# A change to a kernel

A Trainium2 kernel in Tile for eight cores. Each change is traced through the code before it is run; then its result is given, and at the end why.

## The inputs

From the reference program:

~~~python
D_MODEL = 1024
BATCH = 1
SEQ = 2048
DEPTH = 1
CHUNK = 64
Q_BLOCK = 128
EPS = 1e-6
MASK_VALUE = -1e30
MIN_FORGET = 1e-6
D_MIX = D_MODEL
S5_WIDTH = D_MIX // 4
DIFF_WIDTH = 3 * D_MIX // 8
HGRN_WIDTH = D_MIX - S5_WIDTH - DIFF_WIDTH
S5_GROUP = 16
S5_GROUPS = S5_WIDTH // S5_GROUP
S5_STATE = 64
S5_DT_MIN = 1e-3
S5_DT_MAX = 1e-1
DIFF_HEADS = 6
DIFF_VDIM = DIFF_WIDTH // DIFF_HEADS
DIFF_QKDIM = DIFF_VDIM // 2
HGRN_HEADS = 6
HGRN_DIM = HGRN_WIDTH // HGRN_HEADS
D_FF = 2816
CONV_WIDTH = 3
IN_SIZES = (S5_WIDTH,
            DIFF_WIDTH, DIFF_WIDTH, DIFF_WIDTH,
            HGRN_WIDTH, HGRN_WIDTH, HGRN_WIDTH, HGRN_WIDTH)
D_IN = sum(IN_SIZES)
kernel_name = "hybrid_s5_diffattn_hgrn2_convffn"
_first_inputs = setup_float32
_narrow_inputs = setup_float32
~~~

The reference program's inputs, by name, type and shape, before any split over the cores:

~~~text
x: bfloat16 [1, 2048, 1024]
norm_mix_g: bfloat16 [1, 1024]
w_in: bfloat16 [1, 1024, 2944]
s5_lambda_re: bfloat16 [1, 16, 64]
s5_lambda_im: bfloat16 [1, 16, 64]
s5_log_step: bfloat16 [1, 16]
s5_b_re: bfloat16 [1, 16, 64, 16]
s5_b_im: bfloat16 [1, 16, 64, 16]
s5_c_re: bfloat16 [1, 16, 16, 64]
s5_c_im: bfloat16 [1, 16, 16, 64]
s5_d: bfloat16 [1, 256]
s5_w_glu: bfloat16 [1, 256, 256]
diff_lambda_q1: bfloat16 [1, 32]
diff_lambda_k1: bfloat16 [1, 32]
diff_lambda_q2: bfloat16 [1, 32]
diff_lambda_k2: bfloat16 [1, 32]
diff_subln_g: bfloat16 [1, 64]
hgrn_lb_logits: bfloat16 [1, 384]
hgrn_norm_g: bfloat16 [1, 64]
w_out: bfloat16 [1, 1024, 1024]
norm_ffn_g: bfloat16 [1, 1024]
w_up: bfloat16 [1, 1024, 2816]
w_gate: bfloat16 [1, 1024, 2816]
conv_w: bfloat16 [1, 3, 2816]
conv_b: bfloat16 [1, 2816]
w_down: bfloat16 [1, 2816, 1024]
final_norm_g: bfloat16 [1024]
~~~

## The kernel

This version passes the check below. Parts that the changes do not touch are left out, as marked.

~~~python
import math
import ml_dtypes
import numpy as np
from concourse import mybir
import concourse.bass as bass
BF = mybir.dt.bfloat16
F32 = mybir.dt.float32
I32 = mybir.dt.int32
U16 = mybir.dt.uint16
ACT = mybir.ActivationFunctionType
ALU = mybir.AluOpType
AX = mybir.AxisListType
NC = 8
D = 1024
EPS = 1e-6
H = 6
C_U, C_Q, C_K, C_V = 0, 256, 640, 1024
C_HQ, C_HF, C_HI, C_HG = 1408, 1792, 2176, 2560
KW = H * 256
VW = H * 65
VX = 2 * VW + H
NT = 22
SLOPES = [2.0 ** (-8.0 * (i + 1) / H) for i in range(H)]
LEVELS = [64, 32, 16, 8]
def bf16(v):
    import struct
    u = struct.unpack("<I", struct.pack("<f", v))[0]
# ... lines 28 to 34 stand in the diff
    p = np.arange(128)
    rm = np.zeros((NC, 128, 512), np.float32)
    f32c = np.zeros((NC, 128, 16), np.float32)
    mk = np.zeros((NC, 128, H, 128), np.float32)
    qtab = np.zeros((NC, 1, KW), np.float32)
    for c in range(NC):
        q = p % 64
        i = 8 * q + c
        j = np.arange(512)
        R = np.maximum(j[None, :] - i[:, None], 0).astype(np.float64)
        R += np.where(j[None, :] >= 64 * (q[:, None] // 8) + 64, 1e30, 0.0)
        rm[c] = R
        iq = 8 * np.arange(16) + c
        dist = np.maximum(p[:, None] - iq[None, :], 0)
        vis = (p[:, None] < 64) | (np.arange(16)[None, :] >= 8)
# ... lines 50 to 55 stand in the diff
        f32c[c, :, 0:8] = (np.arange(8) < c)[None, :]
        f32c[c, :, 8:16] = 1.0 - f32c[c, :, 0:8]
    kaug = np.ones((6, NC, H, 256), np.float32)
    t = np.arange(256)
    for c in range(NC):
        jhi, jlo = 256 * c + 128 * (t // 128), t % 128
        for rr, v in enumerate((jhi, jlo, jhi, jlo)):
            kaug[rr, c] = v
    bfs = np.zeros((128, TBW + 768), np.float32)
    bfs[:, 0:128] = np.eye(128)
    t = np.arange(128)
    for li, hf in enumerate(LEVELS):
        m = (t[None, :] // hf == p[:, None] // hf + 1) & ((p[:, None] // hf) % 2 == 0)
        bfs[:, 128 + 128 * li:256 + 128 * li] = m
    bfs[:, 640:768] = M29 * ((t[None, :] // 8 == p[:, None] // 8) & (t[None, :] >= p[:, None]))
    z = np.zeros((H, 4, 32))
    for h in range(H):
# ... lines 73 to 76 left out
        for b in (32, 96):
            bfs[b:b + 2, 768 + h] = s1
            bfs[b + 2:b + 4, 768 + h] = s2
    bfs[:, ZO:ZO + 768] = z.reshape(1, -1)
    bfs[:, 1286:1292] = bfs[:, 768:774]
    bfs[[36, 100], 1286:1292] = 0.0
    for c in range(2):
        b = 64 * c
        bfs[b:b + 32, 774 + b:774 + b + 64] = 1.0
        bfs[b:b + 32, 902 + b + 36] = 1.0
# ... lines 87 to 92 stand in the diff
    ax = ("core_a", "core_b", "hbm")
    return {
        "s5_lambda_re": (None, ax, None),
        "s5_lambda_im": (None, ax, None),
        "s5_log_step": (None, ax),
        "s5_b_re": (None, ax, None, None),
        "s5_b_im": (None, ax, None, None),
        "s5_c_re": (None, ax, None, None),
        "s5_c_im": (None, ax, None, None),
    }
def kernel(tc, ins, outs):
    nc = tc.nc
    V, A, G, T, S = nc.vector, nc.scalar, nc.gpsimd, nc.tensor, nc.sync
    groups = [list(range(NC))]
# ... lines 107 to 112 left out
    with es:
# ... lines 114 to 118 left out
        sm = es.enter_context(tc.sbuf_pool(name="sm", bufs=2))
        def p1(name, shape, dt=F32):
            return ps1.tile(shape, dt, name=name, tag="p1")
        def p2(name, shape, dt=F32):
            return ps2.tile(shape, dt, name=name, tag="p2")
        def p3(name, shape, dt=F32):
            return ps3.tile(shape, dt, name=name, tag="p3")
# ... lines 126 to 142 left out
        atp = atx.enter_context(tc.sbuf_pool(name="atp", bufs=2, side="right"))
        pin = ExitStack()
        wip = pin.enter_context(tc.sbuf_pool(name="wip", bufs=1, side="right"))
        hgt = pin.enter_context(tc.sbuf_pool(name="hgt", bufs=1, side="right"))
        xs = wip.tile([128, 2, D], BF, name="xs", tag="xs")
        tbf = cst.tile([128, TBW], BF, name="tbf")
# ... lines 149 to 152 left out
        def wtile(src, pool=None, after=None):
            t = (pool or wst).tile([128, 8, 256], BF, name="w", tag="w")
            if after is not None:
                G.tensor_copy(t[:, 0, 0:2], after)
            S.dma_start(out=t[:], in_=src)
            return t
        wi = {}
        def load_wi(j):
            n = min(256, 2944 - 256 * j)
            t = wst.tile([128, 8, 256], BF, name="w", tag="w")
            S.dma_start(out=t[:, :, 0:n], in_=w_in[0, :, 256 * j:256 * j + n].rearrange("(k p) f -> p k f", p=128))
            wi[j] = t
        for g in range(2):
            (S if g == 0 else A).dma_start(out=xc[:, g], in_=x[0, bass.ds(pid * 256 + g * 128, 128), :])
        S.dma_start(out=tbf[:], in_=bfd[:, 0:TBW])
        A.dma_start(out=rows1[0:8, :], in_=ins["norm_mix_g"][0, :].rearrange("(a b) -> a b", b=128))
# ... lines 169 to 171 left out
        A.dma_start(out=xs[:], in_=xv[bass.ds(pid, 1), :, :].rearrange("o (g p) d -> p (o g) d", p=128))
        for j in (1, 7, 8, 6, 10, 11, 9, 0):
            load_wi(j)
        sK = wip.tile([128, KW], BF, name="sK")
        sV = wip.tile([128, VX], BF, name="sV")
# ... lines 177 to 180 left out
                (V if b == 32 else G).memset(kK[b:b + 32, r:r + 2].rearrange("p r f -> p (r f)").bitcast(F32), 0.0)
        for b in (32, 96):
            G.dma_start(out=kK[b:b + 6].rearrange("p r f -> p (r f)"), in_=kaugd[:, :])
        G.dma_start(out=tf32[:], in_=f32d[bass.ds(pid, 1), :, :].rearrange("o p f -> p (o f)"))
        ident = tbf[:, 0:128]
        hm = tbf[:, 128:768].rearrange("p (l t) -> p l t", t=128)
        E1 = tbf[:, 774:902]
        Eq = tbf[:, 902:1030]
# ... lines 189 to 194 stand in the diff
        mnot = tf32[:, 8:16]
        kvv = wip.tile([128, KN], F32, name="kvv")
        G.iota(kvv[:, 0:5], [[1, 5]], base=0, channel_multiplier=0, allow_small_or_imprecise_dtypes=True)
        G.iota(kvv[:, 5:69], [[4, 64]], base=4, channel_multiplier=0, allow_small_or_imprecise_dtypes=True)
        ABx = wip.tile([128, 2, 4, 32], BF, name="ABx")
        CAx = wip.tile([128, 2, 8, 32], BF, name="CAx")
        G.memset(ABx[:], 0.0)
        G.memset(CAx[:], 0.0)
        s5p = wip.tile([128, 3], BF, name="s5p")
# ... lines 204 to 207 left out
        braw = wip.tile([128, 2, 16], BF, name="braw")
        craw = wip.tile([32, 2, 64], BF, name="craw")
# ... lines 210 to 219 left out
        T.transpose(pt[:, 0:8], rows1[0:8, :], ident[0:8, 0:8])
# ... lines 221 to 225 left out
        def rms_scale(dst, ss, n, width):
            V.tensor_scalar(ss, ss, 1.0 / width, EPS, op0=ALU.mult, op1=ALU.add)
            G.tensor_tensor(dst, ss, mhalf[:, 0:n], op=ALU.pow)
        epsc = cst.tile([128, 1], F32, name="epsc")
        V.memset(epsc[:], EPS)
        def rms_act(dst, ss, width):
            A.activation(ss, ss, ACT.Ln, scale=1.0 / width, bias=epsc[:])
            A.activation(dst, ss, ACT.Exp, scale=-0.5)
        def norm_transpose(xt, gcol, dst, pool):
            ss = sm.tile([128, 2], F32, name="ss")
            rr = sm.tile([128, 2], F32, name="rr")
            for g in range(2):
                scr = p2("scr", [128, D])
                A.activation(scr[:], xt[:, g, :], ACT.Square, accum_out=ss[:, g:g + 1])
                rms_act(rr[:, g:g + 1], ss[:, g:g + 1], D)
            xnt = pool.tile([128, 2, D], BF, name="xnt", tag="xnt", bufs=1)
            for g in range(2):
                V.tensor_scalar(xnt[:, g, :], xt[:, g, :], rr[:, g:g + 1], None, op0=ALU.mult)
                tp = p1("tp", [128, 8, 128], BF)
                for k in range(8):
                    T.transpose(tp[:, k], xnt[:, g, k * 128:(k + 1) * 128], ident)
                V.tensor_tensor(dst(g), tp[:], gcol.unsqueeze(2).to_broadcast([128, 8, 128]), op=ALU.mult)
        hT = wip.tile([128, 8, 256], BF, name="hT")
        hsT = wip.tile([128, 8, 256], BF, name="hsT", tag="hsT")
        norm_transpose(xc, gmix, lambda g: hT[:, :, g * 128:(g + 1) * 128], wip)
        def proj_fm(col, src, n=256):
            j, o = col // 256, col % 256
            p = p1("pf", [128, 256])
            for k in range(8):
                T.matmul(p[:], lhsT=wi[j][:, k, o:o + 128], rhs=src[:, k, :], start=(k == 0), stop=(k == 7))
            return p
        def proj_tm(col, g, src, n=384):
            p = p1("ptm", [128, n])
            c0 = col
            while c0 < col + n:
                j, o = c0 // 256, c0 % 256
                m = min(256 - o, col + n - c0)
                for k in range(8):
                    T.matmul(p[:, c0 - col:c0 - col + m], lhsT=src[:, k, g * 128:(g + 1) * 128], rhs=wi[j][:, k, o:o + m],
# ... lines 265 to 267 left out
        for b in (32, 96):
            V.memset(sK[b:b + 32].bitcast(F32), 0.0)
        V.memset(sV[:, 0:2 * VW].rearrange("p (a e) -> p a e", e=65)[:, :, 64:65], 1.0)
        Qa = kvp.tile([128, H, 256], BF, name="Qa")
        for b in (32, 96):
            V.tensor_copy(Qa[b:b + 32], qs0[b:b + 32, :].unsqueeze(2).to_broadcast([32, H, 256]))
            A.dma_start(out=Qa[b + 5:b + 6].rearrange("p h t -> p (h t)"), in_=qtd[bass.ds(pid, 1), :, :].rearrange("o p f -> (o p) f"))
        for i in range(3):
            p = proj_fm(C_K + 128 * i, hT)
            for r in range(4):
                h, c = (4 * i + r) // 2, r % 2
                eng = V.tensor_copy if r < 2 else A.copy
                eng(sK[64 * c:64 * c + 32, h * 256:(h + 1) * 256], p[32 * r:32 * r + 32, :])
        for g in range(2):
            p = proj_tm(C_V, g, hT)
            V.tensor_copy(sV[:, g * VW:(g + 1) * VW].rearrange("p (h e) -> p h e", e=65)[:, :, 0:64],
                          p[:].rearrange("p (h e) -> p h e", e=64))
        sq = hgt.tile([128, KW], BF, name="sqk", tag="dl", bufs=2)
# ... lines 286 to 294 left out
        with tc.collective(replica_groups=groups, shared_outs=[kK[:], kV[:]], sems=1) as cc:
            (r_,) = cc.sems
            for c in range(2):
                cc.remote_dma_broadcast_einops(kK[64 * c:64 * c + 32], sK[64 * c:64 * c + 32], remote_sem=r_, repeat="R p f -> S p R f")
            cc.remote_dma_broadcast_einops(kV[:], sV[:], remote_sem=r_, repeat="R p f -> S p R f")
            cc.wait_inc(r_, 48, acquire=[kK[:], kV[:]])
        G.dma_start(out=rows1d[:], in_=ins["s5_d"][0, :].rearrange("(a b) -> a b", b=128))
        G.dma_start(out=rows2[0:8, :], in_=ins["norm_ffn_g"][0, :].rearrange("(a b) -> a b", b=128))
        G.dma_start(out=rows2[8:30, :], in_=ins["conv_b"][0, :].rearrange("(a b) -> a b", b=128))
        G.dma_start(out=rows2[30:96, :], in_=ins["conv_w"][0, :, :].rearrange("w (a b) -> (w a) b", b=128))
        for i, nm in enumerate(("diff_lambda_q1", "diff_lambda_k1", "diff_lambda_q2", "diff_lambda_k2")):
            G.dma_start(out=lamv[:, i], in_=ins[nm][0, :].partition_broadcast(128))
        G.dma_start(out=sublng[:], in_=ins["diff_subln_g"][0, :].partition_broadcast(128))
        G.dma_start(out=hnorm[:], in_=ins["hgrn_norm_g"][0, :].partition_broadcast(128))
# ... lines 309 to 326 left out
        def w1(name, shape, dt=F32):
            return wip.tile(shape, dt, name=name)
# ... lines 329 to 360 left out
        sq = hgt.tile([128, KW], BF, name="sqq", tag="dl", bufs=2)
        qn = wip.tile([128, KW], BF, name="qn", tag="xnt")
        A.activation(sq[:], Qa[:].rearrange("p h t -> p (h t)"), ACT.Square)
        tiny = cst.tile([128, 1], F32, name="tiny")
        V.memset(tiny[:], 1e-30)
        pk1 = p2("pk1", [128, 1024])
        pk2 = p2("pk2", [128, 512])
        for n in range(3):
            T.matmul(pk1[:, n * 512:(n + 1) * 512] if n < 2 else pk2[:], lhsT=Eq, rhs=sq[:, n * 512:(n + 1) * 512], start=True, stop=True)
        for n in range(3):
            qnf = hgt.tile([128, 512], F32, name="qnf", tag="dl", bufs=2)
            A.activation(qnf[:], pk1[:, n * 512:(n + 1) * 512] if n < 2 else pk2[:], ACT.Ln, bias=tiny[:])
            A.activation(qn[:, n * 512:(n + 1) * 512], qnf[:], ACT.Exp, scale=0.5)
        pw = w1("pw", [128, 2, 6])
        for a, b, o in ((0, 5, 0), (68, 69, 5)):
            tt(pw[:, :, o:o + b - a], ph[:, :, a:b], mg[:, a:b].unsqueeze(1).to_broadcast([128, 2, b - a]), ALU.mult)
# ... lines 377 to 382 left out
        tt(den, den, t1_, ALU.add)
        V.reciprocal(den, den)
        V.tensor_scalar(nre, pw[:, 0, 1:2], -1.0, None, op0=ALU.add)
        tt(cre, nre, lre, ALU.mult)
        tt(t1_, pw[:, 1, 1:2], lim, ALU.mult)
        tt(cre, cre, t1_, ALU.add)
# ... lines 389 to 391 left out
        tt(cim, cim, t1_, ALU.subtract)
        tt(cim, cim, den, ALU.mult)
        def cmul(ore, oim, are, aim, bre, bim, t):
            V.tensor_tensor(ore, are, bre, op=ALU.mult)
            V.tensor_tensor(t, aim, bim, op=ALU.mult)
            V.tensor_tensor(ore, ore, t, op=ALU.subtract)
            V.tensor_tensor(oim, are, bim, op=ALU.mult)
            V.tensor_tensor(t, aim, bre, op=ALU.mult)
            V.tensor_tensor(oim, oim, t, op=ALU.add)
        Bb = w1("Bb", [128, 2, 16])
        tb = w1("tb", [128, 16])
        cmul(Bb[:, 0], Bb[:, 1], cre.to_broadcast([128, 16]), cim.to_broadcast([128, 16]), braw[:, 0], braw[:, 1], tb[:])
        Cc = w1("Cc", [128, 2, 16])
        p = p2("ct", [64, 2, 32], BF)
        for i in range(2):
            T.transpose(p[:, i], craw[:, i], ident[0:32, 0:32])
# ... lines 408 to 412 left out
        for K_, O_, src_ in ((4, AB, Bb), (5, CA, Cc)):
            s4 = [128, K_, 16]
            cmul(O_[:, 0], O_[:, 1], pw[:, 0, 0:K_].unsqueeze(2).to_broadcast(s4), pw[:, 1, 0:K_].unsqueeze(2).to_broadcast(s4),
                 src_[:, 0].unsqueeze(1).to_broadcast(s4), src_[:, 1].unsqueeze(1).to_broadcast(s4), tc5[:, 0:K_])
        for e in range(2):
            pp = slice(64 * e, 64 * e + 64)
            cc_ = slice(16 * e, 16 * e + 16)
# ... lines 420 to 423 left out
        p = p2("wbt", [128, 2, 128], BF)
        for i in range(2):
            T.transpose(p[:, i], ABx[:, i].rearrange("p k c -> p (k c)"), ident)
        V.tensor_copy(s5s[:, 0:256], p[:].rearrange("p i n -> p (i n)"))
        p = p2("tpt", [128, 128])
# ... lines 429 to 433 left out
        with tc.collective(replica_groups=groups, shared_outs=[s5sa[:], s5ta[:]], sems=1) as cc:
            (r_,) = cc.sems
            cc.remote_dma_broadcast_einops(s5sa[:], s5s[:], remote_sem=r_, repeat="R p f -> S p R f")
            cc.remote_dma_broadcast_einops(s5ta[:], s5t[:], remote_sem=r_, repeat="R p f -> S p R f")
            cc.wait_inc(r_, 32, acquire=[s5sa[:], s5ta[:]])
        def maxpass(h, Rm, Qbd, Z):
            mx = sm.tile([128, 4], F32, name="mx")
            Cht = wip.tile([128, 1024], F32, name="Ch", tag="xs")
            Ch = Cht[:, 0:512]
            G.tensor_scalar(Ch, Rm[:, 0:512], -2.0 * SLOPES[h], None, op0=ALU.mult)
            mp = sm.tile([128, 4, 2], F32, name="mp")
            for u in (3, 2, 1, 0):
                for b0 in range(0, u + 1, 2):
                    nbk = min(2, u + 1 - b0)
# ... lines 448 to 454 stand in the diff
                        V.tensor_reduce(mp[:, u, 0:1] if b0 == 0 else mp[:, u, 1:2], p[:, 0:512 * npl], axis=AX.X, op=ALU.max)
                    if u == 3 and b0 == 2:
                        V.tensor_tensor(mp[:, u, 0:1], mp[:, u, 0:1], mp[:, u, 1:2], op=ALU.max)
                    if npl < nbk:
                        V.tensor_tensor_reduce(p[:, 512 * npl:512 * nbk], p[:, 512 * npl:512 * nbk], Ch, 1.0,
                                               -3e38 if u == 0 else mp[:, u, 0:1], op0=ALU.add, op1=ALU.max,
                                               accum_out=mx[:, u:u + 1])
            V.tensor_scalar(mx[:], mx[:], -1.0, None, op0=ALU.mult)
            V.tensor_copy(Z[:, h, :, 4], mx[:])
            V.tensor_tensor(Z[:, h, :, 5], mx[:], Z[:, h, :, 4], op=ALU.subtract)
            p = p2("ra", [128, 2, 512])
            for c in range(2):
                for u in range(4):
                    T.matmul(p[64 * c + 32:64 * c + 64, c, u * 64:(u + 1) * 64], lhsT=Z[64 * c:64 * c + 64, h, u],
                             rhs=ident[64 * c:64 * c + 64, 64 * c:64 * c + 64], start=True, stop=True)
            for c in range(2):
                b = 64 * c + 32
                V.tensor_copy(Qa[b:b + 32, h, :], p[b:b + 32, c, 0:256])
        kmx = sm.tile([128, H], F32, name="kmx")
        V.tensor_reduce(kmx[:], kV[:, :, KMC:KMC + H].rearrange("p r h -> p h r"), axis=AX.X, op=ALU.max)
        V.tensor_scalar(kmx[:], kmx[:], 0.25, None, op0=ALU.mult)
        half = cst.tile([128, H], F32, name="half")
        V.memset(half[:], 0.5)
        G.tensor_tensor(kmx[:], kmx[:], half[:], op=ALU.pow)
        pk = wip.tile([128, H, 256], BF, name="pk", tag="hsT")
        for r in range(NC):
            V.tensor_tensor(pk[:, :, 32 * r:32 * r + 32], Qa[:, :, 32 * r:32 * r + 32],
                            kK[:, r].rearrange("p (h a s) -> p h a s", h=H, s=8)[:, :, :, bass.ds(pid, 1)].rearrange("p h a o -> p h (a o)"), op=ALU.mult)
        uq = wip.tile([128, H, 256], BF, name="uq", tag="xs")
        V.tensor_tensor(uq[:], qn[:].rearrange("p (h t) -> p h t", h=H), kmx[:].unsqueeze(2).to_broadcast([128, H, 256]), op=ALU.mult)
        pkf = pk[:].rearrange("p h t -> p (h t)")
        uqf = uq[:].rearrange("p h t -> p (h t)")
        Qaf = Qa[:].rearrange("p h t -> p (h t)")
        pk1 = p2("pk1", [128, 1024])
        pk2 = p2("pk2", [128, 512])
        gp = sm.tile([128, 4], F32, name="gp")
# ... lines 491 to 494 left out
        for o_, a, b in ((pk1[:], 0, 1024), (pk2[:], 1024, 1536)):
            for c in range(2):
                q32 = slice(64 * c + 32, 64 * c + 64)
                V.scalar_tensor_tensor(Qaf[q32, a:b], uqf[q32, a:b], -1.0, o_[q32, :], op0=ALU.mult, op1=ALU.add)
            V.tensor_tensor_reduce(o_, uqf[:, a:b], o_, 1.0, 0.0, op0=ALU.add, op1=ALU.max,
                                   accum_out=gp[:, a // 1024:a // 1024 + 1])
        V.tensor_tensor(gp[:, 2:3], gp[:, 0:1], gp[:, 1:2], op=ALU.max)
        fl = sm.tile([128, 1], BF, name="fl")
        V.tensor_scalar(fl[:], gp[:, 2:3], 66.0, None, op0=ALU.is_gt)
        onec = cst.tile([128, 1], BF, name="onec")
        V.memset(onec[:], 1.0)
        pfl = p2("pfl", [1, 1])
        T.matmul(pfl[:], lhsT=fl[:], rhs=onec[:], start=True, stop=True)
        fli = sm.tile([1, 1], I32, name="fli")
        V.tensor_copy(fli[:], pfl[:])
        def kblk(c, h, j):
            return kK[64 * c:64 * c + 64, j // 2, h * 256 + (j % 2) * 128:h * 256 + (j % 2) * 128 + 128]
# ... lines 512 to 540 stand in the diff
            p = proj_fm(C_HF + 128 * i, hT)
            V.tensor_scalar(ff[:, i], p[:], -40.0, None, op0=ALU.max)
        A.activation(ff[:], ff[:], ACT.Exp, scale=-1.0)
        V.tensor_scalar(ff[:], ff[:], 999999.0, None, op0=ALU.min)
        lf = hgt.tile([128, 3, 256], F32, name="lf", tag="dl", bufs=2)
        A.activation(lf[:], ff[:], ACT.Ln, bias=1.0)
        fo = hgt.tile([128, 768], BF, name="fo", tag="el", bufs=2)
        A.activation(fo[:], lf[:].rearrange("p i t -> p (i t)"), ACT.Exp, scale=-1.0)
        G.tensor_tensor(kk[:].rearrange("p i t -> p (i t)"), ff[:].rearrange("p i t -> p (i t)"), fo[:], op=ALU.mult)
        bb = hgt.tile([128, 3, 256], F32, name="bb")
        ones = cst.tile([128, 1], F32, name="ones")
        V.memset(ones[:], 1.0)
        for i in range(3):
            V.tensor_tensor_scan(bb[:, i], ones[:].to_broadcast([128, 256]), lf[:, i], 0.0, op0=ALU.mult, op1=ALU.subtract)
        for i in range(3):
            p = proj_fm(C_HQ + 128 * i, hT)
            V.tensor_scalar(qq[:, i], p[:], -40.0, None, op0=ALU.max)
# ... lines 558 to 560 left out
        for src in (qq, sg):
            sf_ = src[:].rearrange("p a b -> p (a b)")
            e1 = hgt.tile([128, 768], BF, name="e1", tag="el", bufs=2)
            e2 = hgt.tile([128, 768], F32, name="e2", tag="dl", bufs=2)
            e3 = hgt.tile([128, 768], BF, name="e3", tag="el", bufs=2)
            A.activation(e1[:], sf_, ACT.Exp, scale=-1.0)
            A.activation(e2[:], e1[:], ACT.Ln, bias=1.0)
            A.activation(e3[:], e2[:], ACT.Exp, scale=-1.0)
            V.tensor_tensor(sf_, sf_, e3[:], op=ALU.mult)
        G.tensor_tensor(sg[:].rearrange("p g (h e) -> p (g h) e", e=64), sg[:].rearrange("p g (h e) -> p (g h) e", e=64),
                        hnorm[:].unsqueeze(1).to_broadcast([128, 12, 64]), op=ALU.mult)
# ... lines 572 to 578 left out
        STW = 3 * 64 + 3 + 16
        st = hgp.tile([128, STW], F32, name="st")
        sta = hgp.tile([128, NC, STW], F32, name="sta")
        A.activation(st[:, 192:195], bb[:, :, 255], ACT.Exp)
        bbf = bb[:].rearrange("p i t -> p (i t)")
        kkf = kk[:].rearrange("p i t -> p (i t)")
        qqf = qq[:].rearrange("p i t -> p (i t)")
# ... lines 586 to 589 left out
        def scores(lh, rh, li):
            for e in range(2):
                hp = slice(64 * e, 64 * e + 64)
                for i0, ni in ((0, 2), (2, 1)):
                    p = p1("hs", [128, 4, 128])
                    for i in range(i0, i0 + ni):
                        for g in range(2):
                            ts_ = slice(g * 128, (g + 1) * 128)
                            T.matmul(p[:, (i - i0) * 2 + g], lhsT=lh[hp, i, ts_], rhs=rh[hp, i, ts_], start=True, stop=True)
                    o_ = SM[:, e, i0:i0 + ni].rearrange("p i g t -> p (i g) t")
                    m_ = hm[:, li].unsqueeze(1).to_broadcast([128, 2 * ni, 128])
# ... lines 601 to 604 left out
        dl = hgt.tile([128, 768], F32, name="dl", tag="dl", bufs=2)
        bv = bbf.rearrange("p (n b) -> p n b", b=8)
        G.tensor_tensor(dl[:].rearrange("p (n b) -> p n b", b=8), bv, bv[:, :, 3:4].to_broadcast([128, 96, 8]), op=ALU.subtract)
        XD = hgt.tile([128, 3, 256], BF, name="XD", tag="X", bufs=2)
        XQ = hgt.tile([128, 3, 256], BF, name="XQ", tag="X", bufs=2)
        el = hgt.tile([128, 768], BF, name="el", tag="el", bufs=2)
        A.activation(el[:], dl[:], ACT.Exp, bias=m20[:])
        V.tensor_tensor(XQ[:].rearrange("p i t -> p (i t)"), el[:], qqf, op=ALU.mult)
        el = hgt.tile([128, 768], BF, name="el", tag="el", bufs=2)
        A.activation(el[:], dl[:], ACT.Exp, scale=-1.0)
# ... lines 615 to 617 left out
        el = hgt.tile([128, 768], BF, name="el", tag="el", bufs=2)
        A.activation(el[:], bbf, ACT.Exp)
        V.tensor_tensor(qe[:].rearrange("p i t -> p (i t)"), el[:], qqf, op=ALU.mult)
        ke = hgt.tile([128, 3, 256], BF, name="ke", tag="X", bufs=2)
        el = hgt.tile([128, 768], BF, name="el", tag="el", bufs=2)
        for i in range(3):
            A.activation(el[:, i * 256:(i + 1) * 256], bb[:, i], ACT.Exp, scale=-1.0, bias=bb[:, i, 255:256])
        V.tensor_tensor(ke[:].rearrange("p i t -> p (i t)"), el[:], kkf, op=ALU.mult)
        keT = hgt.tile([128, 2, 384], BF, name="keT", tag="el", bufs=2)
        for g in range(2):
            p = p1("ket", [128, 384], BF)
            for i in range(3):
                T.transpose(p[:, i * 128:(i + 1) * 128], ke[:, i, g * 128:(g + 1) * 128], ident)
# ... lines 631 to 666 left out
        with tc.collective(replica_groups=groups, shared_outs=[sta[:]], sems=1) as cc:
            (r_,) = cc.sems
            cc.remote_dma_broadcast_einops(sta[:], st[:], remote_sem=r_, repeat="R p f -> S p R f")
            cc.wait_inc(r_, 16, acquire=[sta[:]])
        for li, hf in enumerate([128] + LEVELS):
# ... lines 672 to 675 left out
            X = hgt.tile([128, 3, 256], BF, name="X", tag="X", bufs=2)
# ... lines 677 to 707 left out
        S.dma_start(out=wglu[:], in_=ins["s5_w_glu"][0].rearrange("(k p) f -> p k f", p=128))
        def wff_src(i):
            nm = ("w_up", "w_gate")[i % 2]
            return ins[nm][0, :, (i // 2) * 256:(i // 2 + 1) * 256].rearrange("(k p) f -> p k f", p=128)
        wfs = [wtile(wff_src(i)) for i in range(5)]
        post = hgs.enter_context(tc.sbuf_pool(name="hgo", bufs=1))
        sub8 = cst.tile([128, 64], F32, name="sub8")
        V.tensor_scalar(sub8[:], sublng[:], 0.8, None, op0=ALU.mult)
        mixT = atp.tile([128, 8, 256], BF, name="mixT", bufs=1)
        lam = cst.tile([128, 8], F32, name="lam")
# ... lines 718 to 743 left out
        def hgrn_out(sbd):
            Yc = post.tile([128, 2, 384], F32, name="Yc", tag="D")
            for i in range(3):
                for g in range(2):
                    p = pa("ho", [128, 128])
                    T.matmul(p[:], lhsT=qe[:, i, g * 128:(g + 1) * 128], rhs=sbd[:, i], start=True, stop=False)
                    for e in range(2):
                        vs = slice(i * 128 + e * 64, i * 128 + e * 64 + 64)
# ... lines 752 to 754 left out
                    A.copy(Yc[:, g, i * 128:(i + 1) * 128], p[:])
            sqc = post.tile([128, 2, 384], F32, name="sqc", tag="B")
            ssx = post.tile([128, 12], F32, name="ssx")
            rrx = post.tile([128, 12], F32, name="rrx")
            V.tensor_tensor(sqc[:], Yc[:], Yc[:], op=ALU.mult)
            V.tensor_reduce(ssx[:], sqc[:].rearrange("p g (h e) -> p (g h) e", e=64), axis=AX.X, op=ALU.add)
            rms_act(rrx[:], ssx[:], 64)
            V.tensor_tensor(Yc[:].rearrange("p g (h e) -> p (g h) e", e=64), Yc[:].rearrange("p g (h e) -> p (g h) e", e=64),
                            rrx[:].unsqueeze(2).to_broadcast([128, 12, 64]), op=ALU.mult)
# ... lines 764 to 766 left out
        def hgrn_fin(ycb):
            for g in range(2):
                p = p1("yct", [128, 3, 128], BF)
                for i in range(3):
                    T.transpose(p[:, i], ycb[:, g, i * 128:(i + 1) * 128], ident)
                A.copy(mixT[:, 5:8, g * 128:(g + 1) * 128], p[:])
        def s5_carry(stm):
# ... lines 774 to 777 left out
            mlr = mless.unsqueeze(2).to_broadcast([128, 8, 8])
            are, aim = (s5ta[:, :, 129 + i].unsqueeze(1).to_broadcast([128, 8, 8]) for i in range(2))
            G.tensor_tensor(M[:, :, 0, 0], are, mlr, op=ALU.mult)
            G.tensor_tensor(M[:, :, 0, 0], M[:, :, 0, 0], mnot.unsqueeze(2).to_broadcast([128, 8, 8]), op=ALU.add)
# ... lines 782 to 785 left out
            for r in range(1, NC - 1):
                V.tensor_tensor(xn2[:], M[:, r], xin[:].unsqueeze(2).to_broadcast([128, 2, 2, 8]), op=ALU.mult)
                V.tensor_tensor(xin[:], xn2[:, 0], xn2[:, 1], op=ALU.add)
                V.tensor_tensor(xin[:], xin[:], stm[:, r].rearrange("p (i q) -> p i q", i=2), op=ALU.add)
# ... lines 790 to 792 left out
            for i in range(2):
                V.tensor_tensor(xt8[:], s5ta[:, :, 128], xin[:, i], op=ALU.mult)
                V.tensor_tensor(zin[:, i, :, 0], zin[:, i, :, 0], xt8[:], op=ALU.add)
                V.tensor_tensor_scan(zz[:, i].rearrange("p q j -> p (q j)"), r4[:].rearrange("p q j -> p (q j)"),
                                     zin[:, i].rearrange("p q j -> p (q j)"), 0.0, op0=ALU.mult, op1=ALU.add)
# ... lines 798 to 802 left out
            V.tensor_tensor(XP[:, 0, :, 1:64], zin[:, 0, :, 0:63], zt[:, 0, :, 0:63], op=ALU.subtract)
            V.tensor_tensor(XP[:, 1, :, 1:64], zin[:, 1, :, 0:63], zt[:, 1, :, 0:63], op=ALU.add)
            return XP, zt
        def sigm(o, a):
            A.activation(o, a, ACT.Exp, scale=-1.0)
            A.activation(o, o, ACT.Ln, bias=1.0)
            A.activation(o, o, ACT.Exp, scale=-1.0)
        def s5_out(XP, zt):
# ... lines 811 to 822 left out
            for f in range(2):
                V.scalar_tensor_tensor(ysf[:, f], uT[:, f], pc1[:, 8 + f:9 + f], py[:, f], op0=ALU.mult, op1=ALU.add)
            y2 = post.tile([128, 2, 256], F32, name="y2")
            A.activation(y2[:], ysf, ACT.Square)
            V.tensor_scalar(y2[:], y2[:], 0.0713548162726, 1.59576912161, op0=ALU.mult, op1=ALU.add)
# ... lines 828 to 830 left out
            V.tensor_tensor(zg[:], y2[:], ysf, op=ALU.mult)
            return zg
        def s5_fin(zg):
            for m in range(2):
                p = p1("glu", [128, 256])
                for k in range(2):
                    T.matmul(p[:], lhsT=wglu[:, k, m * 128:(m + 1) * 128], rhs=zg[:, k], start=(k == 0), stop=(k == 1))
                t = sm.tile([128, 256], F32, name="tg")
# ... lines 839 to 849 stand in the diff
            if h == 2:
                ycb_ = hgrn_out(sbd_)
            if h == 3:
                hgrn_fin(ycb_)
                zg_ = s5_out(*xp_)
            if h == 4:
                s5_fin(zg_)
                hgs.close()
                xmp = es.enter_context(tc.sbuf_pool(name="xmp", bufs=1))
                gfin = xmp.tile([128, D], BF, name="gfin")
# ... lines 860 to 938 stand in the diff
            for n in range(2):
                for k in (0, 1, 5, 6, 7, 2, 3, 4):
                    T.matmul(p[:, n * 512:(n + 1) * 512], lhsT=mixT[:, k, g * 128:(g + 1) * 128],
                             rhs=wof[k // 2][:, k % 2, n * 512:(n + 1) * 512], start=(k == 0), stop=(k == 4))
            V.tensor_tensor(xm[:, g], p[:], xc[:, g], op=ALU.add)
        atx.close()
        ph1.close()
# ... lines 946 to 952 left out
        with tc.collective(replica_groups=groups, shared_outs=[halo[:, 1:9, :]], sems=1) as cc:
            (r_,) = cc.sems
            cc.remote_dma_broadcast_einops(halo[:, 1:9, :], hs_[:], remote_sem=r_, repeat="R p f -> S p R f")
            cc.wait_inc(r_, 16, acquire=[halo[:, 1:9, :]])
        V.tensor_copy(h2[:, :, 0:2], halo[:, bass.ds(pid, 1), :].rearrange("p o (k t) -> p (o k) t", t=2))
        act = fin.tile([128, NT, 256], BF, name="act")
        wfs += [wtile(wff_src(i), wsb, after=halo[:, 1, 0:2]) for i in range(9, 17)]
        wfs += [wtile(wff_src(i), after=halo[:, 1, 0:2]) for i in range(17, 22)]
        wds = []
        for q in range(11):
            t = fin.tile([128, 2, D], BF, name="wd", tag="wd", bufs=11)
            G.tensor_copy(t[:, 0, 0:2], halo[:, 1, 0:2])
            S.dma_start(out=t[:], in_=ins["w_down"][0, q * 256:(q + 1) * 256, :].rearrange("(k p) f -> p k f", p=128))
            wds.append(t)
        cb = pc2[:, 8:30]
        cw = [pc2[:, 30 + 22 * w:52 + 22 * w] for w in range(3)]
        for t in range(NT):
            wup, wgt = wfs[2 * (t // 2)], wfs[2 * (t // 2) + 1]
            cs = slice((t % 2) * 128, (t % 2) * 128 + 128)
            if t % 2 == 0:
                pug = p2("pug", [128, 2, 512])
                pu = pug[:, 0, 0:258]
                pg = pug[:, 1, 0:256]
            else:
                pu = p1("pu", [128, 258])[:]
                pg = p3("pg", [128, 256])[:]
# ... lines 979 to 984 left out
            V.scalar_tensor_tensor(u2[:], pu[:, 1:257], cw[1][:, t:t + 1], u2[:], op0=ALU.mult, op1=ALU.add)
            V.scalar_tensor_tensor(u2[:], pu[:, 0:256], cw[0][:, t:t + 1], u2[:], op0=ALU.mult, op1=ALU.add)
# ... lines 987 to 992 left out
        for g in range(2):
            p = p2("dn", [128, D])
# ... lines 995 to 998 left out
            V.tensor_tensor(xm[:, g], p[:], xm[:, g], op=ALU.add)
            ss = sm.tile([128, 1], F32, name="ssf")
            rr = sm.tile([128, 1], F32, name="rrf")
            scr = p2("scr", [128, D])
            A.activation(scr[:], xm[:, g], ACT.Square, accum_out=ss[:])
            rms_scale(rr[:], ss[:], 1, D)
            of = fin.tile([128, D], BF, name="of", bufs=2)
            V.scalar_tensor_tensor(of[:], xm[:, g], rr[:], gfin[:], op0=ALU.mult, op1=ALU.mult)
            with tc.collective(replica_groups=groups, shared_outs=[oall[:, g]], sems=1) as cc:
                (r_,) = cc.sems
                cc.remote_dma_broadcast_einops(oall[:, g], of[:], remote_sem=r_, repeat="R p f -> S p R f")
                cc.wait_inc(r_, 16, acquire=[oall[:, g]])
            S.dma_start(out=out[0, :, :].rearrange("(r g p) f -> g p r f", g=2, p=128)[g], in_=oall[:, g])
~~~

## The check

Each version is built for the chip and then run in the instruction-level simulator with its race detector on. The run must end, and the outputs must be finite and agree with the reference within bounds. A version can fail by a data race, a semaphore race, a deadlock, NaN or inf, wrong values, a read of memory that it has not written, or a refusal by the build. The simulator fills memory that was never written with NaN and refuses most reads of bytes that still belong to an earlier tile. Tile gives a tile its slot at its first write; tiles of one tag take their slots in the order in which the code first writes them, while other ready work may be reordered; a deadlock over slots is found when the kernel is built.

## Change 1, to the kernel above

~~~diff
--- before.py
+++ after.py
@@ -28,7 +28,7 @@
     u = (u + 0x7FFF + ((u >> 16) & 1)) & 0xFFFF0000
     return struct.unpack("<f", struct.pack("<I", u))[0]
 M29 = 2.0 ** 29
-TBW = 2060 - 768
+TBW = 2060 - 768 + 64
 ZO = TBW
 KMC = 2 * VW
 def core_tables():
@@ -50,6 +50,7 @@
         for h in range(H):
             m = -2.0 * SLOPES[h] * dist + np.where(vis, 0.0, -1e30)
             mk[c, 0:16, h] = mk[c, 64:80, h] = m.T
+            mk[c, 16, h] = mk[c, 80, h] = -1e30
         il = 8 * np.arange(256) + c
         for h in range(H):
             qtab[c, 0, h * 256:(h + 1) * 256] = [bf16(-SLOPES[h] * v) for v in il]
@@ -87,6 +88,10 @@
         bfs[b:b + 32, 1030 + b + 36] = -0.5
         for rr in range(32, 38):
             bfs[b + rr, 1158 + b + rr] = 1.0
+    for b in (0, 64):
+        bfs[b:b + 16, 1292:1308] = np.eye(16)
+        bfs[b + 16, 1324:1340] = 1.0
+        bfs[b:b + 16, 1340:1356] = np.eye(16)
     bt = ml_dtypes.bfloat16
     return rm, f32c, kaug.astype(bt).reshape(6, NC * H * 256), bfs.astype(bt), qtab.astype(bt), mk.astype(bt)
 def input_shard_spec():
@@ -189,6 +194,7 @@
         Es = tbf[:, 1030:1158]
         Ia = tbf[:, 1158:1286]
         qs0 = tbf[:, 1286:1292]
+        pat = tbf[:, 1292:1356].rearrange("p (a q) -> p a q", a=2)
         Mk = cst.tile([128, H, 128], BF, name="Mk")
         G.dma_start(out=Mk[:], in_=mkd[bass.ds(pid, 1), :, :, :].rearrange("o p h f -> p (o h) f"))
         mless = tf32[:, 0:8]
@@ -448,7 +454,7 @@
                     p = p2("sm", [128, 1024])
                     for bi in range(nbk):
                         r = b0 + bi
-                        T.matmul(p[:, bi * 512:(bi + 1) * 512].rearrange("p (r t) -> p r t", r=2), lhsT=Qbd[:, h, u],
+                        T.matmul(p[:, bi * 512:(bi + 1) * 512].rearrange("p (r t) -> p r t", r=2), lhsT=Qbd[:, h % 3, u],
                                  rhs=kK[:, 2 * r:2 * r + 2, h * 256:(h + 1) * 256], start=True, stop=True)
                     npl = nbk - 1 if b0 + nbk == u + 1 else nbk
                     if npl > 0:
@@ -512,29 +518,32 @@
         def vblk(h, j):
             o = (j % 2) * VW + h * 65
             return kV[:, j // 2, o:o + 65]
+        PDs = [atp.tile([128, 2, 2, 8, 128], BF, name="PD%d" % i, bufs=1) for i in range(2)]
+        for t in PDs:
+            for c in range(2):
+                G.memset(t[:, c].rearrange("p d j q -> p (d j q)").bitcast(F32), 0.0)
         unsafe = nc.values_load(fli[0:1, 0:1], min_val=0, max_val=128)
         with tc.If(unsafe > 0):
             if True:
                 Rm = wip.tile([128, 1024], F32, name="Rm", tag="hsT")
                 S.dma_start(out=Rm[:, 0:512], in_=rmd[bass.ds(pid, 1), :, :].rearrange("o p f -> p (o f)"))
-                PT0 = atp.tile([128, 2, 9, 256], BF, name="PT")
-                PT1 = atp.tile([128, 2, 9, 256], BF, name="PT")
-                Zt = PT0[:].rearrange("p c r l -> p (c r l)")[:, 0:768]
+                Zt = atp.tile([128, 768], BF, name="Zt", tag="PF")[:]
                 S.dma_start(out=Zt, in_=bfd[:, ZO:ZO + 768])
                 Z = Zt.rearrange("p (h u m) -> p h u m", h=H, u=4)
-                Qbd = PT1[:].rearrange("p c r l -> p (c r l)")[:, 0:H * 512].rearrange("p (h u m) -> p h u m", h=H, u=4)
-                G.memset(Qbd, 0.0)
-                for c in range(2):
-                    V.tensor_copy(Qbd[64 * c:64 * c + 64, :, :, 64 * c:64 * c + 64],
-                                  Qa[64 * c:64 * c + 64].rearrange("p h (u q) -> p h u q", u=4))
-                    b = 64 * c + 32
-                    V.tensor_copy(Qbd[b:b + 32, :, :, 64 * c:64 * c + 64],
-                                  qs0[b:b + 32, :].unsqueeze(2).unsqueeze(3).to_broadcast([32, H, 4, 64]))
+                Qb = [(atp, wip)[i].tile([128, 3, 4, 128], BF, name="Qb%d" % i, tag=("PF", "xnt")[i]) for i in range(2)]
+                for i in range(2):
+                    G.memset(Qb[i][:], 0.0)
+                    for c in range(2):
+                        V.tensor_copy(Qb[i][64 * c:64 * c + 64, :, :, 64 * c:64 * c + 64],
+                                      Qa[64 * c:64 * c + 64, 3 * i:3 * i + 3].rearrange("p h (u q) -> p h u q", u=4))
+                        b = 64 * c + 32
+                        V.tensor_copy(Qb[i][b:b + 32, :, :, 64 * c:64 * c + 64],
+                                      qs0[b:b + 32, 3 * i:3 * i + 3].unsqueeze(2).unsqueeze(3).to_broadcast([32, 3, 4, 64]))
                 for h in range(H):
-                    maxpass(h, Rm, Qbd, Z)
+                    maxpass(h, Rm, Qb[h // 3], Z)
         ff = hgt.tile([128, 3, 256], F32, name="ff", tag="dl", bufs=2)
-        kk = hgt.tile([128, 3, 256], BF, name="kk")
-        qq = hgt.tile([128, 3, 256], BF, name="qq")
+        kk = wip.tile([128, 3, 256], BF, name="kk", tag="sV")
+        qq = wip.tile([128, 3, 256], BF, name="qq", tag="sK")
         vv = hgp.tile([128, 2, 384], BF, name="vv")
         sg = hgp.tile([128, 2, 384], BF, name="sg")
         for i in range(3):
@@ -839,11 +848,74 @@
                 V.tensor_scalar(t[:], p[:], -40.0, None, op0=ALU.max)
                 sigm(t[:], t[:])
                 V.tensor_tensor(mixT[:, m], t[:], zg[:, m], op=ALU.mult)
-        idd = [ident[64 * c:64 * c + 64, 64 * c:64 * c + 16].unsqueeze(1) for c in range(2)]
-        for h in range(H):
+        pend = []
+        def pop():
+            if pend:
+                pend.pop(0)()
+        Yats = {}
+        def pv(h, PF, PD, po, c):
+            for g in range(2):
+                for j in range(8 * g + 8):
+                    if j < 8 * g:
+                        w = PF[:, c, j]
+                    else:
+                        w = PD[:, c, g, j - 8 * g]
+                    T.matmul(po[:, g * 2 + c, 0:65], lhsT=w, rhs=vblk(h, j),
+                             start=(c == 0 and g == 0 and j == 0), stop=(c == 1 and g == 1 and j == 15))
+        def head_out(h, po):
             e_ = h % 2
             if e_ == 0:
-                Yat = atp.tile([128, 2, 128], F32, name="Yat")
+                Yats[h // 2] = atp.tile([128, 2, 128], F32, name="Yat")
+            Yat = Yats[h // 2]
+            rs = sm.tile([128, 4], F32, name="rs")
+            t1 = sm.tile([128, 2, 64], F32, name="t1")
+            pov = po[:].rearrange("p (g c) e -> p g c e", c=2)
+            V.reciprocal(rs[:], po[:, :, 64])
+            V.tensor_scalar(rs[:, 1:4:2], rs[:, 1:4:2], lam[:, 4:5], None, op0=ALU.mult)
+            ya = Yat[:, :, e_ * 64:(e_ + 1) * 64]
+            V.tensor_tensor(ya, pov[:, :, 0, 0:64], rs[:, 0:3:2].unsqueeze(2).to_broadcast([128, 2, 64]), op=ALU.mult)
+            V.tensor_tensor(t1[:], pov[:, :, 1, 0:64], rs[:, 1:4:2].unsqueeze(2).to_broadcast([128, 2, 64]), op=ALU.mult)
+            V.tensor_tensor(ya, ya, t1[:], op=ALU.subtract)
+            if e_ == 1:
+                kt = h // 2
+                sq = atp.tile([128, 2, 128], F32, name="sqa", bufs=1)
+                ssx = sm.tile([128, 4], F32, name="ssa")
+                rrx = sm.tile([128, 4], F32, name="rra")
+                V.tensor_tensor(sq[:], Yat[:], Yat[:], op=ALU.mult)
+                V.tensor_reduce(ssx[:], sq[:].rearrange("p g (h e) -> p (g h) e", e=64), axis=AX.X, op=ALU.add)
+                rms_act(rrx[:], ssx[:], 64)
+                yb = atp.tile([128, 2, 128], BF, name="yb")
+                for g in range(2):
+                    for e in range(2):
+                        V.scalar_tensor_tensor(yb[:, g, e * 64:e * 64 + 64], Yat[:, g, e * 64:e * 64 + 64],
+                                               rrx[:, 2 * g + e:2 * g + e + 1], sub8[:], op0=ALU.mult, op1=ALU.mult)
+                return yb
+        yRs = {}
+        def pair_send(kt, yb):
+            p = p3("ybt", [128, 2, 128], BF)
+            for g in range(2):
+                T.transpose(p[:, g], yb[:, g], ident)
+            yS = atp.tile([128, 8, 32], BF, name="yS")
+            yR = atp.tile([128, 8, 32], BF, name="yR")
+            V.tensor_copy(yS[:].rearrange("p s a -> p (s a)"), p[:].rearrange("p g t -> p (g t)"))
+            with tc.collective(replica_groups=groups, shared_outs=[yR[:]], sems=1) as cc:
+                (r_,) = cc.sems
+                cc.remote_dma_broadcast_einops(yR[:], yS[:], remote_sem=r_, rearrange="R P S F -> S P R F")
+                cc.wait_inc(r_, 16, acquire=[yR[:]])
+            yRs[kt] = yR
+        def pair_recv(kt):
+            V.tensor_copy(mixT[:, 2 + kt].rearrange("p (a r) -> p r a", r=8), yRs[kt][:])
+        def finish_head(h, po):
+            yb = head_out(h, po)
+            if yb is not None and h < H - 1:
+                pend.append(lambda: None)
+                pend.append(lambda: pair_send(h // 2, yb))
+                pend.extend([lambda: None] * 3)
+                pend.append(lambda: pair_recv(h // 2))
+            elif yb is not None:
+                pair_send(h // 2, yb)
+                pair_recv(h // 2)
+        for h in range(H):
             if h == 1:
                 sbd_, stm_ = hgrn_carry()
                 xp_ = s5_carry(stm_)
@@ -860,79 +932,54 @@
                 G.dma_start(out=gfin[:], in_=ins["final_norm_g"][:].partition_broadcast(128))
                 wsx = ExitStack()
                 wsb = wsx.enter_context(tc.sbuf_pool(name="wsb", bufs=12, reuse_waits="tile"))
-            PT = atp.tile([128, 2, 9, 256], BF, name="PT")
-            for r0 in (0, 4):
-                pc_ = [p2("st", [128, 1024]) for c in range(2)]
+            PF = atp.tile([128, 2, 8, 128], BF, name="PF")
+            PD = PDs[h % 2]
+            def tri(dst, c, a, first=True, last=True):
+                cp = slice(64 * c, 64 * c + 64)
+                w = 128 - 32 * a
+                for d in range(2):
+                    for u in range(2):
+                        T.matmul(dst[:, 2 * d + u], lhsT=kblk(c, h, 8 * d + 2 * a + u),
+                                 rhs=Qa[cp, h, 128 * d + 32 * a:128 * d + 128],
+                                 start=(first and d == 0 and u == 0), stop=False)
+                for d in range(2):
+                    T.matmul(dst[:, 2 * d:2 * d + 2, 0:32], lhsT=Mk[cp, h], rhs=pat[cp], start=False, stop=(last and d == 1))
+            for c in range(2):
+                cp = slice(64 * c, 64 * c + 64)
+                p = p2("st", [128, 8, 128])
+                for j in range(8):
+                    T.matmul(p[:, j], lhsT=kblk(c, h, j), rhs=Qa[cp, h, 128:256], start=(j % 4 == 0), stop=(j % 4 == 3))
+                A.activation(PF[:, c], p[:], ACT.Exp)
+                if c == 1:
+                    pop()
+            p = p2("st", [128, 2, 4, 128])
+            for c in range(2):
+                tri(p[:, c], c, 0)
+            A.activation(PD[:, :, :, 0:2].rearrange("p c d j q -> p (c d) (j q)"),
+                         p[:].rearrange("p c (d u) q -> p (c d) (u q)", u=2), ACT.Exp)
+            pop()
+            p = p2("st", [128, 2, 512])
+            for c in range(2):
+                tri(p[:, c, 0:384].rearrange("p (b q) -> p b q", q=96), c, 1)
+            for c in range(2):
+                A.activation(PD[:, c, :, 2:4, 32:128], p[:, c, 0:384].rearrange("p (d u q) -> p d u q", d=2, u=2), ACT.Exp)
+            pop()
+            p = p2("st", [128, 1024])
+            for a_, w, o in ((2, 64, 0), (3, 32, 512)):
+                pz = p[:, o:o + 8 * w].rearrange("p (c b q) -> p c b q", c=2, b=4)
                 for c in range(2):
-                    cp = slice(64 * c, 64 * c + 64)
-                    for rb in (r0, r0 + 2):
-                        for r in (rb, rb + 1):
-                            o = (r - r0) * 256
-                            T.matmul(pc_[c][:, o + 16 * r:o + 256], lhsT=kblk(c, h, r), rhs=Qa[cp, h, 16 * r:256], start=(r == rb), stop=False)
-                            if r > 0:
-                                T.matmul(pc_[c][:, o:o + 16 * r], lhsT=kblk(c, h, 16 - r), rhs=Qa[cp, h, 256 - 16 * r:256],
-                                         start=False, stop=False)
-                        o = (rb - r0) * 256
-                        dB = pc_[c][:, o:o + 512].rearrange("p (r l) -> p r l", l=256)[:, (1 if rb == 0 else 0):2, 0:16]
-                        T.matmul(dB, lhsT=Mk[cp, h], rhs=idd[c].to_broadcast([64, 1 if rb == 0 else 2, 16]), start=False, stop=False)
-                        dA = pc_[c][:, o + 16 * rb:o + 16 * rb + 32].rearrange("p (r e) -> p r e", e=16)
-                        dA = bass.AP(dA.tensor, dA.offset, [list(dA.ap[0]), [272, 2], [1, 16]])
-                        T.matmul(dA, lhsT=Mk[cp, h], rhs=idd[c].to_broadcast([64, 2, 16]), start=False, stop=True)
+                    tri(pz[:, c], c, a_, first=(c == 0), last=(c == 1))
                 for c in range(2):
-                    A.activation(PT[:, c, r0:r0 + 4, :].rearrange("p r l -> p (r l)"), pc_[c][:], ACT.Exp)
-            pl = p2("sl", [128, 2, 512])
-            for c in range(2):
-                T.matmul(pl[:, c, 0:128], lhsT=kblk(c, h, 8), rhs=Qa[64 * c:64 * c + 64, h, 128:256], start=True, stop=False)
-                T.matmul(pl[:, c, 0:16], lhsT=Mk[64 * c:64 * c + 64, h], rhs=ident[64 * c:64 * c + 64, 64 * c:64 * c + 16], start=False, stop=True)
-            A.activation(PT[:, :, 8, 128:256], pl[:, :, 0:128], ACT.Exp)
-            po = p3("po", [65, 2, 256])
-            for c in range(2):
-                for j in range(16):
-                    if j <= 8:
-                        src = PT[:, c, j, 16 * j:256]
-                    else:
-                        src = PT[:, c, 16 - j, 0:256 - 16 * j]
-                    T.matmul(po[:, c, 16 * j:256], lhsT=vblk(h, j), rhs=src, start=(j == 0), stop=(j == 15))
-            oT = atp.tile([65, 2, 256], BF, name="oT")
-            A.copy(oT[:], po[:])
-            pt_ = p3("otp", [128, 4, 66], BF)
-            for g in range(2):
-                for c in range(2):
-                    T.transpose(pt_[:, g * 2 + c, 0:65], oT[:, c, g * 128:(g + 1) * 128], ident[0:65, 0:65])
-            rs = sm.tile([128, 4], F32, name="rs")
-            V.reciprocal(rs[:], pt_[:, :, 64])
-            for g in range(2):
-                V.tensor_scalar(rs[:, 2 * g + 1:2 * g + 2], rs[:, 2 * g + 1:2 * g + 2], lam[:, 4:5], None, op0=ALU.mult)
-                t1 = sm.tile([128, 64], F32, name="t1")
-                V.tensor_scalar(t1[:], pt_[:, 2 * g + 1, 0:64], rs[:, 2 * g + 1:2 * g + 2], None, op0=ALU.mult)
-                V.scalar_tensor_tensor(Yat[:, g, e_ * 64:(e_ + 1) * 64], pt_[:, 2 * g, 0:64], rs[:, 2 * g:2 * g + 1], t1[:],
-                                       op0=ALU.mult, op1=ALU.subtract)
-            if e_ == 1:
-                kt = h // 2
-                sq = atp.tile([128, 2, 128], F32, name="sqa", bufs=1)
-                ssx = sm.tile([128, 4], F32, name="ssa")
-                rrx = sm.tile([128, 4], F32, name="rra")
-                V.tensor_tensor(sq[:], Yat[:], Yat[:], op=ALU.mult)
-                V.tensor_reduce(ssx[:], sq[:].rearrange("p g (h e) -> p (g h) e", e=64), axis=AX.X, op=ALU.add)
-                rms_act(rrx[:], ssx[:], 64)
-                yb = atp.tile([128, 2, 128], BF, name="yb")
-                for g in range(2):
-                    for e in range(2):
-                        V.scalar_tensor_tensor(yb[:, g, e * 64:e * 64 + 64], Yat[:, g, e * 64:e * 64 + 64],
-                                               rrx[:, 2 * g + e:2 * g + e + 1], sub8[:], op0=ALU.mult, op1=ALU.mult)
-                p = p3("ybt", [128, 2, 128], BF)
-                for g in range(2):
-                    T.transpose(p[:, g], yb[:, g], ident)
-                yS = atp.tile([128, 8, 32], BF, name="yS")
-                yR = atp.tile([128, 8, 32], BF, name="yR")
-                V.tensor_copy(yS[:].rearrange("p s a -> p (s a)"), p[:].rearrange("p g t -> p (g t)"))
-                with tc.collective(replica_groups=groups, shared_outs=[yR[:]], sems=1) as cc:
-                    (r_,) = cc.sems
-                    cc.remote_dma_broadcast_einops(yR[:], yS[:], remote_sem=r_, rearrange="R P S F -> S P R F")
-                    cc.wait_inc(r_, 16, acquire=[yR[:]])
-                V.tensor_copy(mixT[:, 2 + kt].rearrange("p (a r) -> p r a", r=8), yR[:])
-                if kt == 2:
-                    wfs += [wtile(wff_src(i), wsb, after=yR[:, 0, 0:2]) for i in range(5, 9)]
+                    A.activation(PD[:, c, :, 2 * a_:2 * a_ + 2, 32 * a_:128],
+                                 pz[:, c].rearrange("p (d u) q -> p d u q", d=2), ACT.Exp)
+            pop()
+            po = p3("po", [128, 4, 66])
+            pend.insert(0, lambda h=h, PF=PF, PD=PD, po=po: pv(h, PF, PD, po, 0))
+            pend.insert(1, lambda h=h, PF=PF, PD=PD, po=po: (pv(h, PF, PD, po, 1), finish_head(h, po)))
+            if h == H - 1:
+                while pend:
+                    pop()
+        wfs += [wtile(wff_src(i), wsb, after=yRs[2][:, 0, 0:2]) for i in range(5, 9)]
         xm = xmp.tile([128, 2, D], F32, name="xm")
         for g in range(2):
             p = p2("op", [128, D])
~~~

### Trace

1. The hunks in order.
- `TBW` grows by 64, so `ZO` moves.
- Row 16 (and 80) of `mk` becomes -1e30. Columns 1292 to 1355 of `bfs` hold the new patterns, and `pat` views them as [128, 2, 32].
- `maxpass` indexes `Qbd[:, h % 3, u]`.
- `PDs` are two zeroed tiles in `atp`.
- In the `If`, `Zt` and `Qb[0]` take tag "PF" and `Qb[1]` takes "xnt". `kk` and `qq` take wip tags "sV" and "sK".
- The head loop is rewritten: `PF`, `PD`, `tri`, a `pend` list, `pv` with queries on partitions, `head_out`, and a split send and receive.
- The four `w_up`/`w_gate` loads move after the loop.

2. Table. Is the mask right? For u=0 `pat` holds eye(16) in q 0..15 and zeros in 16..31. For u=1 row 16 is one in q 0..15 and eye(16) sits in 16..31. Key block j belongs to this core's queries from 16j. With a=1, d=0, u=1, j is 3 and its diagonal starts at query 48. The output starts at 32·a = 32, so its first 16 queries get -1e30 and the next 16 get `m.T`. Rows 17..63 are zero in both operands. The same pattern stands at rows 64..127. The values are right.

3. `maxpass`. `Qb[h // 3]` with `h % 3` covers heads 0..5: h=0 reads Qb0 slot 0, h=3 reads Qb1 slot 0, h=5 reads Qb1 slot 2. Each tile is memset, then filled from `Qa[..., 3 * i:3 * i + 3]`. Closed by those lines.

4. Slots. Does a tag hold too many live tiles? "PF" has two: Zt, Qb0, then PF of each head. PF(h) is read by `pv` during head h+1, and PF(h+2) is first written after that. Qb1 is 3·4·128·2 = 3072 bytes against 4096 for `xnt`; `qn`'s last printed reader is `uq`, earlier. `kk` needs 1536 bytes and `sV` has 786·2 = 1572; `qq` fits `sK`'s 3072. Their printed predecessors are read by the broadcasts, which come earlier. The readers in the left-out lines cannot be checked.

5. Space. In `atp`, PT and oT freed 18432 + 2048 = 20480 bytes, while PD and PF take 16384 + 8192 = 24576. `t1` adds 512 and `tbf` 128, and `hgt` loses 3072. The whole total cannot be formed, because pools are left out.

6. `pend`, by hand. Head 0: the pops find nothing, and the two `pv` calls of head 0 are queued. Head 1: pop 1 runs `pv` c=0, pop 2 runs c=1 and `head_out(0)`. Head 2: pop 2 finishes head 1 and appends noop, send, three noops, recv; pop 4 sends pair 0. Head 4: pop 4 receives pair 0. Head 5: pop 4 sends pair 1. The final drain runs both `pv` of head 5, sends and receives pair 2, then receives pair 1. All of `mixT[:, 2:5]` is written, and `yRs[2]` exists before the moved loads. yR2 takes yR0's slot, whose reader came at head 4. The `finish_head` lambdas close over its own `h` and `yb`, and the `pv` lambdas bind defaults, so no late binding.

7. Does `PD` hold unwritten bytes? The activations write `32 * a_:128` of blocks 2a and 2a+1, and the `G.memset` loops zero both tiles whole. g=0 reads PD d=0, j 0..7; g=1 reads PF 0..7 and PD d=1. Every byte has a writer.

8. `po`, [128, 4, 66] fp32, is 1056 bytes, one bank. The sole start is c=0, g=0, j=0. The later columns are disjoint with clear bits, so their first matmul overwrites. Each contraction uses all 128 partitions, so there is one row tile. `V.reciprocal` and the multiplies each take one PSUM tensor. This group is sound.

9. The `st` banks. The PF part uses one two-bank tile per c, start at j=0 and j=4: one row half per bank. For a=0, `p[:, c]` is 4·128 = 512 fp32, exactly one bank for each c. For a=1, `p[:, c, 0:384]` lies in a [128, 2, 512] tile, again one bank for each c.

10. Now a=2 and a=3: `for a_, w, o in ((2, 64, 0), (3, 32, 512))`, `pz = p[:, o:o + 8 * w].rearrange("p (c b q) -> p c b q", c=2, b=4)`. With a=2, c=0 occupies columns 0..255 and c=1 256..511, both in bank 0 of the tile. With a=3, c=0 occupies 512..639 and c=1 640..767, both in bank 1. The flags `first=(c == 0), last=(c == 1)` treat this as one group in one bank.

11. Which array rows write them? `cp = slice(64 * c, 64 * c + 64)`, and `kblk` slices `kK[64 * c:64 * c + 64]`. So c=0 runs on rows 0..63 and c=1 on rows 64..127: different row tiles, each writing all 128 output partitions. In order, the last c=0 matmul is `lhsT=Mk[cp, h]` into `dst[:, 2:4, 0:32]`, and the next TensorE matmul is c=1's `kblk(1, h, 4)`, with no wait between. Does queue order suffice? The Trainium skill's tensor engine page says matmuls on different row groups run concurrently, starting about 4 ns apart. Its PSUM page says different row tiles must not access one bank at the same time, that software must separate them, and that a clash raises PSUM_COLLISION or gives wrong sums.

12. Could something separate them? Between the two `tri` calls stands no activation, no other tile and no semaphore: both c loops finish before the `A.activation` calls. Tile gives a pair of TensorE instructions queue order only, and here both halves share one tile. The columns are disjoint, but a bank conflict goes by bank and quadrant, not address. The removed code kept `pc_[c]` and `pl[:, c, ...]` in a separate bank for each c, and `scores` takes a fresh tile per e; the new packing drops that separation. Head 0 meets it at a=2, and every head repeats it.

13. Rest. The deferred sends add no cyclic wait in the printed order: p3's order is po, po, ybt, each read before the next pair needs it, though the pool's depth is left out.

14. Weighing. Arithmetic, coverage, slots and order close. The fault is the pair of row tiles writing one PSUM bank for a=2 and a=3, unordered beyond the queue, on every head. A space refusal is possible but unsupported by any printed total. The expected end is a PSUM bank conflict reported as a race; the chance of passing lies in the check not seeing two writes of the same engine.

Verdict before the run: it fails with a data race (chance of passing: 23 in 100).

### Result

The version failed with a data race.

~~~text
concourse.bass_interp.WorkerRaceCondition: Worker process crashed during simulation: 1 (exit code 1), 2 (exit code 1), 3 (exit code 1), 4 (exit code 1), 5 (exit code 1), 6 (exit code 1), 7 (exit code 1), 8 (exit code 1)
Worker 1 raised bass_rust.PsumBankConflict: PSUM bank conflict (core 0): PE WRITE(st_1449) and the earlier PE WRITE(st_1449) both use PSUM bank 4, partitions 0-31, and nothing orders them: the earlier instruction is PE instruction #660 and engine PE is only synchronized with PE instructions through #634. PSUM collision: two Tensor Engine matmuls from different row tiles (stationary operands at SBUF partitions 0 and 64, tiling mode 64x128) write the same PSUM bank quadrant (partitions 0-127 and 0-127) without ordering. The PE array runs different row tiles of one tiling mode concurrently; on tr [cut]
Prior Instruction I-1455 :  PE Matmult out=[dt.float32@st_1449_set+128:[[1024, 128], [64, 2], [1, 32]]] in=[dt.bfloat16@tbf_140_set+1292:[[1356, 64], [1, 64]], dt.bfloat16@Mk_189_set:[[768, 64], [1, 128]]] start_tensor_calc=False stop_tensor_calc=False tile_size=(64, 128) tile_position=(0, 0) ldweights=False  layer=timed_kernel
Current Instruction I-1456 :  PE Matmult out=[dt.float32@st_1449_set+256:[[1024, 128], [1, 64]]] in=[dt.bfloat16@Qa_260_set+98368:[[1536, 64], [1, 64]], dt.bfloat16@kK_176_set+789504:[[12288, 64], [1, 128]]] start_tensor_calc=False stop_tensor_calc=False tile_size=(64, 128) tile_position=(64, 0) ldweights=False  layer=timed_kernel
Prior Instruction Traceback:
File "kernel.py", line 971, in kernel
tri(pz[:, c], c, a_, first=(c == 0), last=(c == 1))
File "kernel.py", line 946, in tri
T.matmul(dst[:, 2 * d:2 * d + 2, 0:32], lhsT=Mk[cp, h], rhs=pat[cp], start=False, stop=(last and d == 1))
~~~

## Trying a fix

Steps 10 to 12 found this fault. In st_1449, offset 128 is the a=2, c=0 mask matmul (I-1455, row tile 0); offset 256 is c=1's first matmul (I-1456, row tile 64), both in bank 4. Each c needs its own bank; a=3 has the same slip.

~~~diff
--- before.py
+++ after.py
@@ -965,12 +965,12 @@
                 A.activation(PD[:, c, :, 2:4, 32:128], p[:, c, 0:384].rearrange("p (d u q) -> p d u q", d=2, u=2), ACT.Exp)
             pop()
-            p = p2("st", [128, 1024])
-            for a_, w, o in ((2, 64, 0), (3, 32, 512)):
-                pz = p[:, o:o + 8 * w].rearrange("p (c b q) -> p c b q", c=2, b=4)
-                for c in range(2):
-                    tri(pz[:, c], c, a_, first=(c == 0), last=(c == 1))
-                for c in range(2):
+            p = p2("st", [128, 2, 512])
+            for c in range(2):
+                for a_, w, o in ((2, 64, 0), (3, 32, 256)):
+                    tri(p[:, c, o:o + 4 * w].rearrange("p (b q) -> p b q", b=4), c, a_, first=(a_ == 2), last=(a_ == 3))
+            for c in range(2):
+                for a_, w, o in ((2, 64, 0), (3, 32, 256)):
                     A.activation(PD[:, c, :, 2 * a_:2 * a_ + 2, 32 * a_:128],
-                                 pz[:, c].rearrange("p (d u) q -> p d u q", d=2), ACT.Exp)
+                                 p[:, c, o:o + 4 * w].rearrange("p (d u q) -> p d u q", d=2, u=2), ACT.Exp)
             pop()
             po = p3("po", [128, 4, 66])
~~~

Each bank now takes one row tile: a=2 fills columns 0 to 255 and a=3 columns 256 to 383 of bank c. The a=2 start clears the bank's bits, so a=3 without a start overwrites its disjoint columns, and one stop ends the group before any read. The tile keeps its 4096 bytes. The main risk is a later fault in the deferred sends or the weight loads, which the early stop at head 0 would have hidden. Chance of passing: 80 in 100.

The patched version passed the check.

The run confirms that one bank per c lifts the conflict, and that nothing behind it in the deferred sends or weight loads fails the check (not run on a chip). The patch cures the fault and keeps the packing into one tile. It gives up reading `a_` = 2 while `a_` = 3 is still being written, since each bank now holds both. A separate tile per `a_`, with one bank for each c, would also do.

## Why change 1 failed

The rule goes by bank and quadrant, and PE queue order does not separate different row tiles of one tiling mode; it stands in the Trainium skill's PSUM page. Before the change, `pc_[c]` and `pl[:, c, ...]` gave each c banks of its own.

A run on a chip would be at risk as well (not run): the PSUM page measured error 1004 for such pairs at four or more fp32 columns per matmul, and wrong sums at one or two.

The trace in hindsight. The forecast was right, by the true cause. Steps 10 to 12 decided it, and step 11 even named the exact pair, the `Mk` matmul and then `kblk(1, h, 4)`.

One step is false in a detail that did not decide the result: step 13 gives p3's order as po, po, ybt, which holds only for pair 0. By step 6, pair 1 is sent at head 5's fourth pop, after the `pv` of head 4, so the order goes on po, po, po, ybt and then po, ybt.

Steps 4, 5 and 13 rested partly on left-out lines: later readers of `sV` and `sK`, the space total, the depth of p3. Step 14's doubt about space is settled, since the program was built and simulated. Its doubt whether the check sees two writes of one engine is settled too. The patched version's pass bears out the order of sends in step 6 and the slots in step 4 as far as this check reaches.

To carry over. When a change packs matmuls whose operands start at different SBUF partitions (here 0 and 64) into one PSUM tile, compute the bank and the 32-partition quadrants that each writes: different row tiles of one tiling mode that write the same quadrants need different banks, or a wait or an explicit drain between them, since PE queue order and disjoint columns do not suffice.
